# A change to a kernel

A Trainium2 kernel in raw Bass. Each change is traced through the code before it is run; then its result is given, and at the end why.

## The inputs

From the reference program:

~~~python
D_MODEL = 2048
BATCH = 1
SEQ = 256
DEPTH = 1
D_MIX = D_MODEL
DA_WIDTH = D_MIX // 2
DA_HEADS = 8
DA_V_DIM = DA_WIDTH // DA_HEADS
DA_HEAD_DIM = DA_V_DIM // 2
HG_WIDTH = D_MIX - DA_WIDTH
HG_HEADS = 8
HG_V_DIM = HG_WIDTH // HG_HEADS
HG_K_DIM = 128
HG_KEY_WIDTH = HG_HEADS * HG_K_DIM
HG_CHUNK = 64
SPLIT_SIZES = (DA_WIDTH, DA_WIDTH, DA_WIDTH, HG_KEY_WIDTH, HG_KEY_WIDTH, HG_WIDTH, HG_WIDTH)
D_IN = sum(SPLIT_SIZES)
Q_BLOCK = 128
NUM_BUCKETS = 32
MAX_DISTANCE = 128
N_MEM = 256
MEM_HEADS = 4
MEM_HEAD_DIM = D_MODEL // MEM_HEADS
D_FF = 5632
CONV_WIDTH = 3
EPS = 1e-6
CHUNK = 64
HEAD_DIM = 128
D_MIX_2 = D_MODEL
W_A = 6 * HEAD_DIM
W_B = 6 * HEAD_DIM
N_POOL_GROUPS = 4
POOL_WINDOWS = (2, 4, 8, 16)
G_C = HEAD_DIM
W_C = N_POOL_GROUPS * G_C
D_IN_TOT = 3 * W_A + 2 * W_B + W_C
K_SHORT = 3
K_CONFORMER = 31
K_FFN = 3
RMS_EPS = 1e-6
LN_EPS = 1e-5
_drawn_inputs = setup_inputs
def setup_inputs(seed=0):
    out = dict(first_inputs(seed))
    for name, value in second_inputs(seed + 1).items():
        if name != "x":
            out[name + "_2"] = value
    return out
def setup_inputs(seed=0):
    import zlib
    import numpy as np
    out = dict(_drawn_inputs(seed))
    spreads = {}
    factors = {'lam_q1': 8.0,
     'norm_mem_w': 4.077,
     'mem_kv_norm_w': 2.868,
     'conv_b': 3.121,
     'conv_b_bias_2': 6.047,
     'ln_b_bias_2': 8.0,
     'conv_ffn_bias_2': 7.009}
    for name, (base, spread) in spreads.items():
        noise = np.random.default_rng([zlib.crc32(name.encode()), seed]).standard_normal(out[name].shape)
        drawn = base * np.exp(spread * noise) if base else spread * noise
        out[name] = __import__('jax').numpy.asarray(drawn.astype(out[name].dtype))
    for name, factor in factors.items():
        out[name] = (out[name] * factor).astype(out[name].dtype)
    return out
~~~

## The kernel

This version passes the check below. Parts that the changes do not touch are left out, as marked.

~~~python
import concourse.bass as bass
from concourse import mybir
from contextlib import ExitStack, contextmanager
F32 = mybir.dt.float32
F32R = mybir.dt.float32r
U32 = mybir.dt.uint32
ALU = mybir.AluOpType
ACT = mybir.ActivationFunctionType
AX = mybir.AxisListType.X
P = 128
TOK = 256
DM = 2048
KT = DM // P
FF = 5632
FT = FF // P
HEADS = 8
CH = 64
# ... lines 18 to 20 left out
CONF_TAPS = 31
WB = 768
SLOTS = 4
CW = 1024
BANK = 512
# ... lines 26 to 28 left out
BIAS_SCALE = 8.0
# ... lines 30 to 32 left out
UPAD = 2
PPAD = 16
GPAD = CONF_TAPS - 1
# ... lines 36 to 48 left out
    for name, tiles, blocks, kt, token_major, reader in GEMMS:
        g = Gemm()
        g.name, g.tiles, g.blocks, g.kt, g.token_major, g.reader = name, tiles, blocks, kt, token_major, reader
        g.chunks = kt * tiles // 8
        g.first_chunk = chunk
        g.first_block = block
        g.banks = tiles // 2
        g.first_evac = evac[reader]
        g.before = found[GEMMS[len(found) - 1][0]] if found else None
# ... lines 58 to 60 left out
        g.end_chunk = chunk
        g.end_evac = evac[reader]
        found[name] = g
    return found, chunk
STATS = [("da_fm", 0), ("mem_k", 1), ("mem_q", 0), ("up", 1), ("conf", 0), ("up_2", 0), ("up_2", 1), ("down_2", 0)]
STD_END = [2, 4, 5, 6, 8, 9, 10, 11]
def sum_banks(gemms):
    return [3 + 4 * ((gemms[name].first_block + (n not in (3, 5, 6, 7))) % 2) for n, (name, _) in enumerate(STATS)]
# ... lines 69 to 75 stand in the diff
    for name, n, by_dve in GROUPS:
        ready[name], src[name] = r, s
# ... lines 78 to 85 stand in the diff
    ("conv_w", 3 * 2 * FT), ("conv_b", 2 * FT), ("conv_ffn_w_2", 3 * 2 * FT), ("conv_ffn_bias_2", 2 * FT),
    ("conv_a_w_2", 18), ("conv_b_w_2", 6 * CONF_TAPS), ("conv_b_bias_2", 6), ("ln_b_gain_2", 6),
    ("ln_b_bias_2", 6), ("pool_scale_2", 4), ("hg_lb_raw", 16), ("da_subln_w", 1), ("hg_norm_w", 1),
]
PCOL = {}
# ... lines 91 to 102 left out
def spread(ap, n):
    dims = [list(d) for d in ap.ap]
    return bass.AP(ap.tensor, ap.offset, [dims[0], [0, n]] + dims[1:])
# ... lines 106 to 108 left out
LEVELS, CARRY, NHG = 0, 7 * P, 7 * P + TOK
class Steps:
    def __init__(self, eng, sem, count=0):
        self.eng, self.sem, self.n, self.off = eng, sem, count, 0
    def inc(self, ins):
        ins.then_inc(self.sem, 1)
        self.n += 1
        return self.n + self.off
    def wait(self, value=None):
        self.eng.wait_ge(self.sem, self.n + self.off if value is None else value)
# ... lines 119 to 126 left out
def build(nc, A):
    GM, NCHUNK = plan()
    READY, SRC = group_plan()
    SUM_BANK = sum_banks(GM)
    ctx = ExitStack()
    with ctx:
        at = [16512]
# ... lines 134 to 141 left out
        def sem(name):
            return ctx.enter_context(nc.semaphore(name))
        raw = place("raw", [P, SLOTS, CW])
        w_hi = place("w_hi", [P, SLOTS, CW], F32R)
        w_lo = place("w_lo", [P, SLOTS, CW], F32R)
# ... lines 147 to 161 left out
        KB = 1024
# ... lines 163 to 172 left out
        hbuf = inside("hbuf", [P, 4, 2, TOK], 84 * KB)
# ... lines 174 to 176 left out
        bias = inside("bias", [P, HEADS, TOK], 56 * KB)
# ... lines 178 to 206 left out
        y_hi = inside("y_hi", [P, KT, TOK], 0, F32R)
        y_lo = inside("y_lo", [P, KT, TOK], 16 * KB, F32R)
        glu = inside("glu", [P, 6, GPAD + TOK], 32 * KB)
        acc = inside("acc", [P, 6, TOK], 39 * KB)
# ... lines 211 to 213 left out
        ya = inside("ya", [P, 2, TOK], 58 * KB)
# ... lines 215 to 218 left out
        lnz = inside("lnz", [P, 6, TOK], 77 * KB)
        yres = place("yres", [P, KT, 2, TOK], F32, offset=op_at)[:, :, 0]
        ps = ctx.enter_context(nc.psum_tensor("ps", [P, 8, BANK], F32))
        rel_dram = nc.dram_tensor("rel_dram", [HEADS, NREL], F32, kind="Internal").ap()
        def pc(name, i=0, n=1):
            return par[:, PCOL[name] + i:PCOL[name] + i + n]
        def cc(name, i=0, n=P):
            return con[:, CCOL[name] + i:CCOL[name] + i + n]
        ident, ones = cc("ident"), cc("ones")
        raw_loaded = [sem(f"raw_loaded{i}") for i in range(SLOTS)]
        params_loaded, consts_loaded, norm_loaded = sem("params_loaded"), sem("consts_loaded"), sem("norm_loaded")
        small_cleared = sem("small_cleared")
        x_loaded = [sem(f"x_loaded{j}") for j in range(KT // 2)]
        mem_loaded, pool_w_loaded = sem("mem_loaded"), sem("pool_w_loaded")
        table_loaded, rel_stored, rel_loaded = sem("table_loaded"), sem("rel_stored"), sem("rel_loaded")
# ... lines 234 to 240 stand in the diff
        dve_steps, act_steps = sem("dve_steps"), sem("act_steps")
        rel_sum, rel_copied, bias_flipped, bias_made = (sem(n) for n in ("rel_sum", "rel_copied", "bias_flipped", "bias_made"))
        lam_summed, lam_exped, lb_shifted, lb_exped = (sem(n) for n in ("lam_summed", "lam_exped", "lb_shifted", "lb_exped"))
        logits_done, negmax_done, probs_done, attn_done = (sem(n) for n in ("logits_done", "negmax_done", "probs_done", "attn_done"))
        attn_turned, attn_t_done, av_done, da_copied = (sem(n) for n in ("attn_turned", "attn_t_done", "av_done", "da_copied"))
        head_sq, head_mean, head_rstd = sem("head_sq"), sem("head_mean"), sem("head_rstd")
        gate_act, forget_made, log_made, cum_made = (sem(n) for n in ("gate_act", "forget_made", "log_made", "cum_made"))
        cum_exp, kdec_exp, kdec_made = sem("cum_exp"), sem("kdec_exp"), sem("kdec_made")
        kdec_turned, kdec_t_done, diff_made, diff_exp = (sem(n) for n in ("kdec_turned", "kdec_t_done", "diff_made", "diff_exp"))
        level_in, level_mm, level_kept = sem("level_in"), sem("level_mm"), sem("level_kept")
        outer_done, state_made, rec_done, rec_copied = (sem(n) for n in ("outer_done", "state_made", "rec_done", "rec_copied"))
        mlogits_done, mneg_done, mprobs_done, mnormed = (sem(n) for n in ("mlogits_done", "mneg_done", "mprobs_done", "mnormed"))
        mturned, mp_t_done, mpv_done = sem("mturned"), sem("mp_t_done"), sem("mpv_done")
        conv_read, silu_done = sem("conv_read"), sem("silu_done")
        first_kept, up_scaled, tap_made = sem("first_kept"), sem("up_scaled"), sem("tap_made")
# ... lines 256 to 263 stand in the diff
        HOSTS = ("hg_i", 0), ("hg_fm", 0), ("hg_fm", 1), ("hg_fm", 2)
        HOST_PE = [3, 5, 7, 9, 11, 13, 15]
        HOST_EW = [c + 2 for c in HOST_PE]
        def results(parity, i):
            return ps[:, 4 * parity + i].rearrange("p (a t) -> p a t", a=2)
        def run_product(eng, g, split, piece, first=None, extra=None, also=None, slots=None, loops=()):
            base = g.first_chunk // SLOTS
            per = g.chunks // SLOTS
            def one(b, parity):
                static = isinstance(b, int)
                for k in range(SLOTS, g.chunks + SLOTS):
                    if not (g.name == "down_2" and static and b == g.blocks - 1 and k >= g.chunks):
                        split(base + per * b + k // SLOTS, k % SLOTS)
                    if static and b == 0:
                        if first:
                            first(k)
                    else:
                        for i in ([k - SLOTS] if slots is None else slots.get(k, ())):
                            piece(b - 1, i, 1 - parity)
                    if also:
                        also(b, k)
                    if extra and static and b == g.blocks - 1:
                        extra(k)
            one(0, g.first_block % 2)
            last = g.blocks - 1 if extra or also else g.blocks
            pairs = (last - 1) // 2
            if pairs < 2 or also:
                pairs = 0
            if pairs:
                par0 = (g.first_block + 1) % 2
                with eng.Fori(0, pairs) as m:
                    with ExitStack() as inner:
                        for steps, count in loops:
                            inner.enter_context(steps.loop(m, pairs, 2 * count))
                        for d in range(2):
                            one(2 * m + (1 + d), (par0 + d) % 2)
            for b in range(1 + 2 * pairs, g.blocks):
                one(b, (g.first_block + b) % 2)
        def run_halves(eng, g, split, pieces, first, extra=None, loops=()):
# ... lines 303 to 315 left out
            pairs = (g.blocks - 2) // 2 if loops is not None else 0
# ... lines 317 to 332 left out
        def tail(g, piece, at=None):
# ... lines 334 to 338 left out
        def by_slot(fn, k0, pairs):
            def go(k):
                if 0 <= k - k0 < len(pairs):
                    fn(pairs[k - k0])
            return go
        def both(*fns):
            def go(k):
                for fn in fns:
                    fn(k)
            return go
        def at_slot(slot, fn):
            def go(k):
                if k == slot:
                    fn()
            return go
        def host_banks(host):
            return 4 * ((GM[host[0]].first_block + host[1] + 1) % 2)
        def memory_banks(turn):
            return host_banks(("mem_q", 1)) if turn == 0 else host_banks(("mem_o", 0))
        PAIRS_AT_ONCE = {4: (0, 1), 5: (2, 3)}
        MEM_PE = [2, 3, 4, 6, 7, 8, 10]
# ... lines 360 to 366 stand in the diff
            sp.dma_start(raw[:, 0], A["weights"][0]).then_inc(raw_loaded[0], 16)
            sp.dma_start(par[:, norm0], A["params"][:, norm0]).then_inc(norm_loaded, 16)
            for j in range(KT // 2):
                sp.dma_start(x[:, 2 * j:2 * j + 2], A["x"][:, 2 * j:2 * j + 2]).then_inc(x_loaded[j], 16)
                if 0 < j < SLOTS:
                    sp.dma_start(raw[:, j], A["weights"][j]).then_inc(raw_loaded[j], 16)
            def whole_chunks(first, end):
                with sp.Fori(first // SLOTS, end // SLOTS) as i:
                    for s in range(SLOTS):
                        sp.wait_ge(chunk_split, SLOTS * i + s - (SLOTS - 1))
                        sp.dma_start(raw[:, s], A["weights"][SLOTS * i + s]).then_inc(raw_loaded[s], 16)
            columns = A["weights"].rearrange("c p w -> p c w")
            def half_blocks(g):
                with sp.Fori(0, g.blocks // 2) as i:
                    for h in range(2):
                        for c in range(g.chunks):
# ... lines 383 to 385 left out
                            src = two[:, :, h * 512:(h + 1) * 512]
                            dst = raw[:, s].rearrange("p (c w) -> p c w", c=2)
                            sp.wait_ge(chunk_split, g.first_chunk + 2 * g.chunks * i + (n - (SLOTS - 1)))
                            sp.dma_start(dst, src).then_inc(raw_loaded[s], 16)
# ... lines 390 to 396 stand in the diff
        def _(pool):
            pool.wait_ge(x_loaded[1], 16)
            pool.dma_start(relb[0:33, :], A["rel_bias"]).then_inc(table_loaded, 16)
            pool.dma_start(onehot[:, :], A["onehot"]).then_inc(table_loaded, 16)
            pool.dma_start(flip[:, :], A["flip"]).then_inc(table_loaded, 16)
            pool.wait_ge(x_loaded[5], 16)
            rest = slice(PCOL["norm_mix_w"] + KT, NPAR)
            pool.dma_start(par[:, rest], A["params"][:, rest]).then_inc(params_loaded, 16)
            pool.dma_start(con[:, :], A["consts"]).then_inc(consts_loaded, 16)
            pool.dma_start(lam_in[:, :, :], A["lam"].partition_broadcast(P)).then_inc(consts_loaded, 16)
            steps = Steps(pool, pool_steps)
            TT = nc.gpsimd.tensor_tensor
# ... lines 409 to 449 left out
            pool.dma_start(hg_con[:, :], A["hg_consts"]).then_inc(hg_con_loaded, 16)
            pool.wait_ge(level_in, 6)
            pool.dma_start(x[:, :, :], A["x"]).then_inc(x_reloaded, 16)
            pool.wait_ge(operand_ready, READY["mix_h"] + 4)
            pool.dma_start(mem_x[:, :, :], A["mem"]).then_inc(mem_loaded, 16)
            sums(mem_x, once(mem_loaded))
            pool.wait_ge(std_ready, STD_END[1])
            sums(x, of_x(0))
            pool.wait_ge(std_ready, STD_END[2])
            sums(x, of_x(1))
            pool.wait_ge(operand_ready, READY["down"] + FT)
# ... lines 461 to 472 stand in the diff
            pool.wait_ge(std_ready, STD_END[5])
            sums(x, of_x(4))
            pool.wait_ge(operand_ready, READY["down_2"] + FT)
            half_sums(GM["down_2"].first_evac)
            for j in range(8):
                pool.wait_ge(x_updated, 8 * 5 + j + 1)
                pool.dma_start(A["out"][:, 2 * j:2 * j + 2], x[:, 2 * j:2 * j + 2]).then_inc(stored, 16)
            pool.wait_ge(stored, 8 * 16)
        @block.scalar
        def _(act):
            steps = Steps(act, act_steps)
            def split(u, s):
                act.wait_ge(raw_loaded[s], 16 * u + 16)
                if not isinstance(u, int) or u > 0:
                    act.wait_ge(chunk_used, SLOTS * u + (s - SLOTS + 1))
                nc.scalar.activation(w_hi[:, s], raw[:, s], ACT.Copy).then_inc(hi_rounded, 1)
            def read_out(ins):
                ins.then_inc(act_evac, 1)
            def block_done(g, b):
                act.wait_ge(chunk_used, g.first_chunk + g.chunks * b + g.chunks)
            def nothing(b, i, parity):
                pass
            def take_token_major(g, dst, slot):
                def piece(b, i, parity):
# ... lines 497 to 499 left out
                    read_out(nc.scalar.activation(dst(b, i), ps[:, 4 * parity + i], ACT.Copy,
                                                  scale=small[:, 56 + 2 * slot + i // 2:57 + 2 * slot + i // 2]))
                return piece
            def root(n, by_token=False):
# ... lines 504 to 506 left out
                if by_token:
                    nc.scalar.activation(small[:, 56 + 2 * slot:58 + 2 * slot], ps[:, SUM_BANK[n], TOK:TOK + 2], ACT.Sqrt,
                                         scale=1.0 / DM, bias=cc("eps", 0, 1)).then_inc(std_ready, 1)
            def round_pair(j, src, col, ready):
                ready(j)
                for e in range(2):
                    ins = nc.scalar.activation(op_hi[:, 2 * j + e], src[:, 2 * j + e], ACT.Copy, scale=col(2 * j + e))
# ... lines 514 to 648 left out
            def memory_attention(turn, t):
                bank0 = memory_banks(turn)
                if t < 4:
                    item = 4 * turn + t
                    act.wait_ge(mneg_done, item + 1)
                    nc.scalar.activation(mp[:, item % 2], ps[:, bank0, 0:TOK], ACT.Exp, scale=M_SCALE,
                                         bias=small[:, 8 + item % 2:9 + item % 2],
# ... lines 656 to 674 left out
            def feed_forward(g, gd, turn, n, w, bname):
# ... lines 676 to 682 left out
                def taps(b, kind):
# ... lines 684 to 689 left out
                    for t in range(4):
                        ins = nc.scalar.activation(buf[:, t], up[:, t, UPAD:UPAD + TOK], ACT.Identity,
                                                   scale=par[:, bass.ds(PCOL[w] + 4 * FT + kind * FT + t + 4 * b, 1)],
                                                   bias=par[:, bass.ds(PCOL[bname] + kind * FT + t + 4 * b, 1)])
# ... lines 694 to 716 left out
            def two_roots():
                root(4)
                act.wait_ge(second_square, 1)
                nc.scalar.activation(rstd[:, 1], rstd[:, 1], ACT.Sqrt, scale=1.0 / DM, bias=cc("eps", 0, 1)).then_inc(std_ready, 1)
            def conf_gate(b):
                act.wait_ge(dve_evac, GM["conf"].first_evac + 2 * b + 2)
                nc.scalar.activation(ub[:, 1], ub[:, 1], ACT.Sigmoid).then_inc(conf_gated, 1)
            def beside_conf(b, k):
                if (b, k) == (1, 6):
# ... lines 726 to 744 stand in the diff
            def pool_out():
                act.wait_ge(pool_mixed, 1)
                for i in range(4):
                    steps.inc(nc.scalar.activation(pa[:, i, PPAD:PPAD + TOK], ps[:, 3 + 4 * (i // 2), (i % 2) * TOK:(i % 2 + 1) * TOK], ACT.Copy,
                                                   scale=pc("pool_scale_2", i)))
                for j in range(2):
# ... lines 751 to 778 stand in the diff
                        block_done(g, b)
                    read_out(nc.scalar.activation(yres[:, 8 * b + 2 * i:8 * b + 2 * i + 2], results(parity, i), ACT.Copy))
                return piece
            def last_y(g, turn):
                piece, parity = take_y(g), (g.first_block + 1) % 2
                block_done(g, 1)
                for i in range(4):
                    nc.scalar.activation(hbuf[:, i], results(parity, i), ACT.Square).then_inc(y_squared, 1)
                for i in range(4):
# ... lines 788 to 794 stand in the diff
            gate = feed_forward(GM["up_2"], GM["down_2"], 1, 6, "conv_ffn_w_2", "conv_ffn_bias_2")
            run_halves(act, GM["up_2"], split, gate, by_slot(up_2_pair, SLOTS, range(4, 8)))
            run_product(act, GM["down_2"], split, take_y(GM["down_2"]), last_pieces(GM["up_2"], gate), slots=y_slots)
            last_y(GM["down_2"], 1)
        @block.vector
        def _(dve):
            steps = Steps(dve, dve_steps)
            upd = Steps(dve, x_updated)
            STT = nc.vector.scalar_tensor_tensor
            TT = nc.vector.tensor_tensor
            TS = nc.vector.tensor_scalar
            def split(u, s):
                dve.wait_ge(hi_rounded, SLOTS * u + (s + 1))
                TT(w_lo[:, s], raw[:, s], w_hi[:, s].bitcast(F32), ALU.subtract).then_inc(chunk_split, 1)
            def nothing(b, i, parity):
                pass
            def block_done(g, b):
                dve.wait_ge(chunk_used, g.first_chunk + g.chunks * b + g.chunks)
# ... lines 813 to 834 left out
            def rest_of(hi, lo, src, q):
                dve.wait_ge(operand_hi, q + 1)
                TT(lo, src, hi.bitcast(F32), ALU.subtract).then_inc(operand_ready, 1)
            def low_pair(stage, src, col):
                def go(j):
                    dve.wait_ge(operand_hi, READY[stage] + j + 1)
                    for e in range(2):
                        t = 2 * j + e
                        ins = STT(op_lo[:, t], src[:, t], col(t), op_hi[:, t].bitcast(F32), ALU.mult, ALU.subtract)
# ... lines 844 to 1087 left out
            def feed_forward(g, gd, turn, n, w, bname):
# ... lines 1089 to 1100 left out
                def conv(b, kind, tap):
# ... lines 1102 to 1104 left out
                    for t in range(4):
                        if tap == 0:
                            steps.wait(ts[t])
                        ins = STT(buf[:, t], up[:, t, tap:tap + TOK], col(tap, kind, t, b), buf[:, t], ALU.mult, ALU.add)
# ... lines 1109 to 1112 left out
                def product(b):
                    dve.wait_ge(silu_done, turn * g.blocks // 2 + b + 1)
                    dve.wait_ge(conv_read, read0 + 2 * b + 2)
                    TT(cv[:, :], cg[:, :], cv[:, :], ALU.mult).then_inc(operand_src, 4)
# ... lines 1117 to 1143 left out
            def add_two(b, kind, k, parity):
# ... lines 1145 to 1149 left out
                at = 8 * b + 4 * kind + 2 * i
# ... lines 1151 to 1172 left out
            def conf_out(b):
                g = GM["conf"]
                block_done(g, b)
                if b:
                    dve.wait_ge(conf_used, b)
                for i in range(2):
                    scale_out(ub[:, i], (g.first_block + b) % 2, i, 1)
# ... lines 1180 to 1208 stand in the diff
                if (b, k) in CONF_AT:
                    conf_out(b - 1)
                if (b, k - 1) in CONF_AT:
                    conf_glu(b - 1)
                if (b == 1 and k > 9) or (b == 2 and k > 5):
                    some_taps(4)
            run_product(dve, GM["conf"], split, nothing, also=beside_conf,
# ... lines 1216 to 1223 stand in the diff
                steps.inc(TT(pad(dst, n, 0), pad(src, n, 0), pad(src, n, 1 << n), ALU.add))
                steps.wait()
            def pool_means():
                for n in range(4):
# ... lines 1228 to 1231 left out
                for n in range(4):
                    s = (pa if n % 2 == 0 else pb)[:, n, PPAD:PPAD + TOK]
                    ins = TT(s, s, px[:, n, PPAD:PPAD + TOK], ALU.subtract)
                ins.then_inc(pool_made, 1)
            def gated_out(b):
                g = GM["gated"]
                block_done(g, b)
                if b:
                    dve.wait_ge(operand_src, SRC["gated"] + b)
                for i in range(3):
                    scale_out(ua[:, i], (g.first_block + b) % 2, i, 1)
            def gated_conv(b):
                dve.wait_ge(dve_evac, GM["gated"].first_evac + 3 * b + 3)
                t = steps.inc(TT(cvp[:, :, UPAD:UPAD + TOK], ua[:, 1], ua[:, 2], ALU.mult))
# ... lines 1246 to 1252 stand in the diff
                    for e in range(2):
                        steps.wait(ts[e])
                        ts[e] = steps.inc(STT(ya[:, e], cvp[:, e, tap:tap + TOK], pc("conv_a_w_2", 6 * tap + 2 * b + e), ya[:, e], ALU.mult, ALU.add))
# ... lines 1256 to 1262 stand in the diff
                for e in range(2):
                    ins = STT(x[:, 2 * j + e], x[:, 2 * j + e], pc("final_norm_w", 2 * j + e), rstd[:, 0], ALU.mult, ALU.mult)
# ... lines 1265 to 1278 stand in the diff
                        take(GM["pool"], lambda b, i: px[:, 2 * i:2 * i + 2, PPAD:PPAD + TOK], 1)(0, 0, GM["pool"].first_block % 2)
                        take(GM["pool"], lambda b, i: px[:, 2 * i:2 * i + 2, PPAD:PPAD + TOK], 1)(0, 1, GM["pool"].first_block % 2)
                    if k == 5:
                        dve.wait_ge(dve_evac, GM["pool"].end_evac)
# ... lines 1283 to 1290 left out
                if b == 1:
                    if k == 5:
                        gated_conv(0)
                    if k == 6:
                        for j in range(2):
                            rest_of(y_hi[:, 2 * j:2 * j + 2], y_lo[:, 2 * j:2 * j + 2], pa[:, 2 * j:2 * j + 2, PPAD:PPAD + TOK], READY["pool"] + j)
                    if k == 9:
                        gated_low(0)
# ... lines 1299 to 1317 stand in the diff
                    if j >= 4:
                        upd.wait(upd.n - 3)
                    for e in range(2):
                        steps.inc(STT(hbuf[:, j % 4, e], yres[:, 2 * j + e], pc(name, 2 * j + e), rstd[:, 0], ALU.mult, ALU.mult))
                    steps.wait()
                    t = x[:, 2 * j:2 * j + 2]
# ... lines 1324 to 1331 stand in the diff
            for j in range(5):
                if j < 4:
                    add_norm(j)
                if j:
# ... lines 1336 to 1343 left out
                add_norm(j)
        @block.tensor
        def _(pe):
            def mm(out, lhsT, rhs, start, stop):
# ... lines 1348 to 1354 stand in the diff
                            past, pb_ = order[g.first_block + b - 2]
                            pe.wait_ge(evacs[past.reader], past.first_evac + past.banks * (pb_ + 1))
                    else:
                        pe.wait_ge(evacs[g.reader], g.first_evac + g.banks * b - g.banks)
                    for c in range(g.chunks):
                        if at:
                            at(b, c)
                        s = c % SLOTS
# ... lines 1363 to 1369 stand in the diff
                                for half in range(2):
                                    out = ps[:, 4 * parity + 2 * tok + half]
                                    cs = slice(half * BANK, (half + 1) * BANK)
                                    mm(out, hi[:, c, ts], w_hi[:, s, cs], c == 0, False)
                                    mm(out, hi[:, c, ts], w_lo[:, s, cs], False, False)
                                for half in range(2):
                                    out = ps[:, 4 * parity + 2 * tok + half]
                                    cs = slice(half * BANK, (half + 1) * BANK)
                                    last = mm(out, lo[:, c, ts], w_hi[:, s, cs], False, c == g.chunks - 1)
# ... lines 1379 to 1389 stand in the diff
                    one(b, (g.first_block + b) % 2)
                pairs = (g.blocks - peeled) // 2
                if pairs < 2:
                    pairs = 0
# ... lines 1394 to 1399 left out
            def product_halves(g, both, ready, at=None, peeled=2):
                def one(b, parity):
# ... lines 1402 to 1407 left out
                    for c in range(g.chunks):
# ... lines 1409 to 1411 left out
                        pe.wait_ge(chunk_split, g.first_chunk + g.chunks * b + (c + 1))
                        if static and b == 0:
                            pe.wait_ge(operand_ready, ready(2 * c + 1))
                        for j in range(8):
                            k, t = divmod(8 * c + j, 4)
                            cs = slice(j * P, (j + 1) * P)
# ... lines 1418 to 1422 left out
                pairs = (g.blocks - peeled) // 2
# ... lines 1424 to 1427 left out
            def sums(n, by_token=False, weighted=False):
                pe.wait_ge(sums_ready, n + 1)
                bank = SUM_BANK[n]
# ... lines 1431 to 1440 left out
            def beside(n, by_token=False, more=None):
                def at(b, c):
# ... lines 1443 to 1618 left out
            def beside_mem_o(b, c):
                if (b, c) == (0, 0):
                    pe.wait_ge(operand_ready, READY["mem_o"] + 4)
# ... lines 1622 to 1626 left out
            def beside_up(g, n):
                def at(b, c):
# ... lines 1629 to 1635 left out
            product_halves(GM["down"], gu, each("down"), None, 4)
            def pool_mix():
                pe.wait_ge(pool_made, 1)
                pe.wait_ge(pool_w_loaded, 16)
# ... lines 1640 to 1674 stand in the diff
                for e in range(2):
                    mm(ps[:, bank, 0:TOK], ones, sumsq[:, e], e == 0, False)
                for i in range(4):
                    pe.wait_ge(y_squared, 4 * turn + i + 1)
# ... lines 1679 to 1698 left out
def _constants():
# ... lines 1700 to 1705 left out
    levels, half = [], CH // 2
# ... lines 1707 to 1719 left out
def kernel(**inputs):
# ... lines 1721 to 1727 left out
    weights = [_tiles(part(i)) for i in (0, 1, 2, 5, 4, 3, 6)]
# ... lines 1729 to 1733 left out
    conf, pool = 3 * WB, 5 * WB
# ... lines 1735 to 1757 left out
    feed, A = {}, {}
    for n, v in arrays.items():
        feed[f"in_{n}"] = np.ascontiguousarray(v)
        A[n] = nc.dram_tensor(f"in_{n}", v.shape, mybir.dt.from_np(v.dtype), kind="ExternalInput").ap()
# ... lines 1762 to 1766 left out
~~~

## The check

Each version is built for the chip and then run in the instruction-level simulator with its race detector on. The run must end, and the outputs must be finite and agree with the reference within bounds. A version can fail by a data race, a semaphore race, a deadlock, NaN or inf, wrong values, a read of memory that it has not written, or a refusal by the build. The simulator fills memory that was never written with NaN and refuses most reads of bytes that still belong to an earlier tile. The race detector takes semaphore waits and drains, with what follows from them, as order. Queue order serves between TensorE's matmuls and transposes, except in the row-tile case below; on another engine it does not order a compute instruction's write after an earlier compute instruction's read, whatever the distance. It also counts as data races, when nothing orders them, two engines on one PSUM bank and 32-partition quadrant, reads included; two matmuls from different row tiles of one tiling mode into one bank and quadrant; and two Pool instructions in which different Q7 cores both read or both write the same 16 partitions, the cores being counted from each operand's start partition. A wait on an engine's compute instruction covers its earlier compute instructions. Most reads of SBUF or PSUM bytes last written under another tensor's name are refused, padding included.

## Change 1, to the kernel above

~~~diff
--- before.py
+++ after.py
@@ -69,7 +69,7 @@
 GROUPS = [
     ("in", 8, False), ("mix_a", 4, True), ("mix_h", 4, True), ("mem", 8, False), ("mem_q", 8, False),
     ("mem_o", 8, False), ("up", 8, False), ("down", FT, True), ("in_2", 8, False),
-    ("pool", 2, False), ("gated", 1, True), ("conf", 3, False), ("gated_on", 2, True), ("up_2", 8, False), ("down_2", FT, True),
+    ("pool", 2, False), ("gated", 3, True), ("conf", 3, False), ("up_2", 8, False), ("down_2", FT, True),
 ]
 def group_plan():
     ready, src, r, s = {}, {}, 0, 0
@@ -78,8 +78,7 @@
         r += n
         s += n if by_dve else 0
     return ready, src
-def gated_group(of, b):
-    return of["gated"] if b == 0 else of["gated_on"] + b - 1
+OUT_2_ROWS = [0, 1, 2, 3, 10, 11, 12, 13, 14, 15, 4, 5, 6, 7, 8, 9]
 PARAMS = [
     ("norm_mix_w", KT), ("norm_mem_w", KT), ("mem_kv_norm_w", KT), ("norm_ffn_w", KT), ("final_norm_w", KT),
     ("norm_mix_pre_2", KT), ("norm_mix_post_2", KT), ("norm_ffn_pre_2", KT), ("norm_ffn_post_2", KT),
@@ -234,7 +233,7 @@
         hi_rounded, chunk_split, chunk_used = sem("hi_rounded"), sem("chunk_split"), sem("chunk_used")
         act_evac, dve_evac, x_updated = sem("act_evac"), sem("dve_evac"), sem("x_updated")
         hg_con_loaded, pool_steps, sums_ready = sem("hg_con_loaded"), sem("pool_steps"), sem("sums_ready")
-        w_pair_made, taps_shared, y_squared, y_sq_used = (sem(n) for n in ("w_pair_made", "taps_shared", "y_squared", "y_sq_used"))
+        w_pair_made, first_taps, y_squared, y_sq_used = (sem(n) for n in ("w_pair_made", "first_taps", "y_squared", "y_sq_used"))
         root_ready, sum_done, second_square, conf_gated = (sem(n) for n in ("root_ready", "sum_done", "second_square", "conf_gated"))
         operand_src, operand_hi, operand_ready = sem("operand_src"), sem("operand_hi"), sem("operand_ready")
         std_ready = sem("std_ready")
@@ -256,8 +255,7 @@
         conf_used, pool_made, pool_mixed = (sem(n) for n in ("conf_used", "pool_made", "pool_mixed"))
         ln_src, ln_mean, ln_centred, ln_sq, ln_var, ln_std, ln_scaled, ln_read = (
             sem(n) for n in ("ln_src", "ln_mean", "ln_centred", "ln_sq", "ln_var", "ln_std", "ln_scaled", "ln_read"))
-        shared_ready, stored = sem("shared_ready"), sem("stored")
-        shared_added, kk_ready, x_reloaded = sem("shared_added"), sem("kk_ready"), sem("x_reloaded")
+        stored, kk_ready, x_reloaded = sem("stored"), sem("kk_ready"), sem("x_reloaded")
         block = ctx.enter_context(nc.Block())
         def attention_steps(slots):
             return {k: t for t, k in enumerate(slots)}
@@ -360,7 +358,8 @@
         MEM_EW = [4, 5, 6, 8, 9, 10, 12]
         M_SCALE = float(MHT * P) ** -0.5
         CONF_AT = ((1, 8), (2, 4))
-        LN_BANKS = (3, 7)
+        LN_BANK = 3 + 4 * ((GM["out_2"].first_block + 1) % 2)
+        LN_MEAN, LN_VAR = slice(0, TOK), slice(TOK, 2 * TOK)
         @block.sync
         def _(sp):
             norm0 = slice(PCOL["norm_mix_w"], PCOL["norm_mix_w"] + KT)
@@ -390,7 +389,12 @@
             whole_chunks(SLOTS, GM["up"].first_chunk)
             half_blocks(GM["up"])
             half_blocks(GM["down"])
-            whole_chunks(GM["down"].end_chunk, GM["up_2"].first_chunk)
+            whole_chunks(GM["down"].end_chunk, GM["out_2"].first_chunk)
+            for b in range(2):
+                for c, row in enumerate(OUT_2_ROWS):
+                    n = GM["out_2"].first_chunk + KT * b + c
+                    sp.wait_ge(chunk_split, n - (SLOTS - 1))
+                    sp.dma_start(raw[:, n % SLOTS], A["weights"][GM["out_2"].first_chunk + KT * b + row]).then_inc(raw_loaded[n % SLOTS], 16)
             half_blocks(GM["up_2"])
             whole_chunks(GM["up_2"].end_chunk, NCHUNK)
         @block.gpsimd
@@ -461,12 +465,6 @@
             sums(x, of_x(2), weighted=True)
             pool.wait_ge(chunk_used, GM["down"].end_chunk)
             pool.dma_start(pw[:, :, :], A["pool_w"]).then_inc(pool_w_loaded, 16)
-            pool.wait_ge(taps_shared, 2)
-            for tap in range(1, CONF_TAPS):
-                pool.wait_ge(shared_ready, tap)
-                if tap > 1:
-                    pool.wait_ge(shared_added, tap - 1)
-                TT(acc[:, 4:6], acc[:, 4:6], hbuf[:, tap % 4], ALU.add).then_inc(shared_added, 1)
             pool.wait_ge(std_ready, STD_END[4])
             half_sums = lambda first: sums(yres, lambda j: pool.wait_ge(act_evac, first + j + 1), 4)
             half_sums(GM["out_2"].first_evac)
@@ -726,19 +724,14 @@
                     two_roots()
                 if (b, k) in CONF_AT:
                     conf_gate(b - 1)
+                if (b, k - 2) in CONF_AT:
+                    first_tap(b - 1)
+            def first_tap(pair):
+                act.wait_ge(conf_used, pair + 1)
+                for i in (2 * pair, 2 * pair + 1):
+                    nc.scalar.activation(acc[:, i], glu[:, i, 0:TOK], ACT.Identity, scale=pc("conv_b_w_2", i), bias=pc("conv_b_bias_2", i)).then_inc(first_taps, 1)
             run_product(act, GM["conf"], split, nothing, by_slot(in_2_pair, SLOTS + 1, range(6, 8)), also=beside_conf)
-            shared = list(range(1, CONF_TAPS))
-            def shared_taps(n):
-                for tap in shared[:n]:
-                    if tap == 1:
-                        act.wait_ge(conf_used, 3)
-                    if tap > 4:
-                        act.wait_ge(shared_added, tap - 4)
-                    for e in range(2):
-                        ins = nc.scalar.activation(hbuf[:, tap % 4, e], glu[:, 4 + e, tap:tap + TOK], ACT.Copy, scale=pc("conv_b_w_2", 6 * tap + 4 + e))
-                    ins.then_inc(shared_ready, 1)
-                del shared[:n]
-            run_product(act, GM["pool"], split, nothing, both(at_slot(SLOTS, lambda: conf_gate(2)), lambda k: shared_taps(2) if k > 6 else None))
+            run_product(act, GM["pool"], split, nothing, both(at_slot(SLOTS, lambda: conf_gate(2)), at_slot(SLOTS + 2, lambda: first_tap(2))))
             def gated_hi(b):
                 act.wait_ge(operand_src, SRC["gated"] + b + 1)
                 nc.scalar.activation(y_hi[:, 10 + 2 * b:12 + 2 * b], ya[:, :, :], ACT.Copy).then_inc(operand_hi, 1)
@@ -751,28 +744,27 @@
                     steps.wait(steps.n - 2 + 2 * j)
                     nc.scalar.activation(y_hi[:, 2 * j:2 * j + 2], pa[:, 2 * j:2 * j + 2, PPAD:PPAD + TOK], ACT.Copy).then_inc(operand_hi, 1)
             def beside_gated(b, k):
-                shared_taps(2)
                 if (b, k) == (1, 5):
                     pool_out()
                 if (b, k) == (1, 8):
                     gated_hi(0)
-                if (b, k) == (2, 9):
-                    act.wait_ge(ln_centred, 1)
-                    nc.scalar.activation(lnz[:, :, :], acc[:, :, :], ACT.Square).then_inc(ln_sq, 1)
-                if (b, k) == (2, 11):
-                    act.wait_ge(ln_var, 1)
-                    nc.scalar.activation(hbuf[:, 0, 1], ps[:, LN_BANKS[1], 0:TOK], ACT.Sqrt, scale=1.0 / WB, bias=cc("eps", 1, 1)).then_inc(ln_std, 1)
-                if (b, k) == (2, 13):
-                    act.wait_ge(ln_scaled, 1)
-                    for i in range(6):
-                        steps.inc(nc.scalar.activation(lnz[:, i], acc[:, i], ACT.Silu, scale=pc("ln_b_gain_2", i), bias=pc("ln_b_bias_2", i)))
-                if (b, k) == (2, 14):
-                    for j in range(3):
-                        steps.wait(steps.n - 4 + 2 * j)
-                        nc.scalar.activation(y_hi[:, 4 + 2 * j:6 + 2 * j], lnz[:, 2 * j:2 * j + 2], ACT.Copy).then_inc(operand_hi, 1)
-                if (b, k) == (2, 15):
+                if (b, k) == (2, 7):
                     gated_hi(1)
             run_product(act, GM["gated"], split, nothing, also=beside_gated)
+            def ln_square():
+                for j in range(3):
+                    act.wait_ge(ln_centred, j + 1)
+                    nc.scalar.activation(lnz[:, 2 * j:2 * j + 2], acc[:, 2 * j:2 * j + 2], ACT.Square).then_inc(ln_sq, 1)
+            def ln_root():
+                act.wait_ge(ln_var, 1)
+                nc.scalar.activation(hbuf[:, 0, 1], ps[:, LN_BANK, LN_VAR], ACT.Sqrt, scale=1.0 / WB, bias=cc("eps", 1, 1)).then_inc(ln_std, 1)
+            def ln_silu():
+                for j in range(3):
+                    act.wait_ge(ln_scaled, j + 1)
+                    for i in (2 * j, 2 * j + 1):
+                        steps.inc(nc.scalar.activation(lnz[:, i], acc[:, i], ACT.Silu, scale=pc("ln_b_gain_2", i), bias=pc("ln_b_bias_2", i)))
+                    steps.wait()
+                    nc.scalar.activation(y_hi[:, 4 + 2 * j:6 + 2 * j], lnz[:, 2 * j:2 * j + 2], ACT.Copy).then_inc(operand_hi, 1)
             def take_y(g):
                 def piece(b, i, parity):
                     if i == 0:
@@ -788,7 +780,8 @@
                     piece(1, i, parity)
                 root(5 + 2 * turn)
             y_slots = {SLOTS + i: (i,) for i in range(4)}
-            run_product(act, GM["out_2"], split, take_y(GM["out_2"]), at_slot(6, lambda: gated_hi(2)), slots=y_slots)
+            run_product(act, GM["out_2"], split, take_y(GM["out_2"]),
+                        both(at_slot(6, lambda: gated_hi(2)), at_slot(10, ln_square), at_slot(11, ln_root), at_slot(12, ln_silu)), slots=y_slots)
             last_y(GM["out_2"], 0)
             for j in range(4):
                 up_2_pair(j)
@@ -1180,29 +1173,20 @@
             def conf_glu(b):
                 dve.wait_ge(conf_gated, b + 1)
                 TT(glu[:, 2 * b:2 * b + 2, GPAD:GPAD + TOK], ub[:, 0], ub[:, 1], ALU.mult).then_inc(conf_used, 1)
-            def tap_of(tap, i):
-                w = pc("conv_b_w_2", 6 * tap + i)
-                if tap == 0:
-                    return TS(acc[:, i], glu[:, i, 0:TOK], w, pc("conv_b_bias_2", i), ALU.mult, ALU.add)
-                return STT(acc[:, i], glu[:, i, tap:tap + TOK], w, acc[:, i], ALU.mult, ALU.add)
-            todo = [(pair, tap, 2 * pair + e) for pair in range(2) for tap in range(CONF_TAPS) for e in range(2)]
+            todo = [(pair, tap, 2 * pair + e) for pair in range(3) for tap in range(1, CONF_TAPS) for e in range(2)]
             tap_done = {}
             def some_taps(n):
                 for pair, tap, i in todo[:n]:
-                    if tap == 0:
-                        dve.wait_ge(conf_used, pair + 1)
+                    if tap == 1:
+                        dve.wait_ge(first_taps, i + 1)
                     else:
                         steps.wait(tap_done[i])
-                    ins = tap_of(tap, i)
+                    ins = STT(acc[:, i], glu[:, i, tap:tap + TOK], pc("conv_b_w_2", 6 * tap + i), acc[:, i], ALU.mult, ALU.add)
                     if tap < CONF_TAPS - 1:
                         tap_done[i] = steps.inc(ins)
                     else:
                         ins.then_inc(ln_src, 1)
                 del todo[:n]
-            def share_taps():
-                dve.wait_ge(conf_used, 3)
-                for i in (4, 5):
-                    tap_of(0, i).then_inc(taps_shared, 1)
             def beside_conf(b, k):
                 if (b, k) == (1, 6):
                     two_roots()
@@ -1216,8 +1200,8 @@
                         first=both(last_pieces(GM["down"], add_two), by_slot(in_2_pair, SLOTS + 1, range(6, 8)),
                                    at_slot(10, margins)))
             run_product(dve, GM["pool"], split, nothing,
-                        both(at_slot(SLOTS, lambda: conf_out(2)), at_slot(SLOTS + 1, lambda: conf_glu(2)), at_slot(SLOTS + 2, share_taps),
-                             lambda k: some_taps(4) if k > 6 else None))
+                        both(at_slot(SLOTS, lambda: conf_out(2)), at_slot(SLOTS + 1, lambda: conf_glu(2)),
+                             lambda k: some_taps(4) if k > 5 else None))
             pad = lambda buf, lo, back: buf[:, lo:4, PPAD - back:PPAD - back + TOK]
             def window_sums(n):
                 src, dst = (px, pa, pb, pa)[n], (pa, pb, pa, pb)[n]
@@ -1246,7 +1230,7 @@
                 steps.wait(t)
                 ts = []
                 if b:
-                    dve.wait_ge(operand_ready, gated_group(READY, b - 1) + 1)
+                    dve.wait_ge(operand_ready, READY["gated"] + b)
                 for e in range(2):
                     ts.append(steps.inc(TS(ya[:, e], cvp[:, e, 2:2 + TOK], pc("conv_a_w_2", 12 + 2 * b + e), None, ALU.mult)))
                 for tap in (1, 0):
@@ -1256,7 +1240,7 @@
                 steps.wait()
                 TT(ya[:, :, :], ya[:, :, :], ua[:, 0], ALU.mult).then_inc(operand_src, 1)
             def gated_low(b):
-                rest_of(y_hi[:, 10 + 2 * b:12 + 2 * b], y_lo[:, 10 + 2 * b:12 + 2 * b], ya[:, :, :], gated_group(READY, b))
+                rest_of(y_hi[:, 10 + 2 * b:12 + 2 * b], y_lo[:, 10 + 2 * b:12 + 2 * b], ya[:, :, :], READY["gated"] + b)
             def final_norm_pair(j):
                 if j == 0:
                     dve.wait_ge(operand_ready, READY["in_2"] + 8)
@@ -1265,14 +1249,20 @@
                 upd.inc(ins)
             def ln_centre():
                 dve.wait_ge(ln_mean, 1)
-                steps.inc(TS(hbuf[:, 0, 0], ps[:, LN_BANKS[0], 0:TOK], 1.0 / WB, None, ALU.mult))
-                steps.wait()
-                TT(acc[:, :, :], acc[:, :, :], spread(hbuf[:, 0, 0], 6), ALU.subtract).then_inc(ln_centred, 1)
+                for j in range(3):
+                    t = acc[:, 2 * j:2 * j + 2]
+                    STT(t, spread(ps[:, LN_BANK, LN_MEAN], 2), -1.0 / WB, t, ALU.mult, ALU.add).then_inc(ln_centred, 1)
             def ln_scale():
                 dve.wait_ge(ln_std, 1)
                 steps.inc(nc.vector.reciprocal(hbuf[:, 0, 1], hbuf[:, 0, 1]))
                 steps.wait()
-                TT(acc[:, :, :], acc[:, :, :], spread(hbuf[:, 0, 1], 6), ALU.mult).then_inc(ln_scaled, 1)
+                for j in range(3):
+                    t = acc[:, 2 * j:2 * j + 2]
+                    dve.wait_ge(ln_sq, j + 1)
+                    TT(t, t, spread(hbuf[:, 0, 1], 2), ALU.mult).then_inc(ln_scaled, 1)
+            def ln_low():
+                for j in range(3):
+                    rest_of(y_hi[:, 4 + 2 * j:6 + 2 * j], y_lo[:, 4 + 2 * j:6 + 2 * j], lnz[:, 2 * j:2 * j + 2], READY["conf"] + j)
             def beside_gated(b, k):
                 if b == 0:
                     if k == 4:
@@ -1299,19 +1289,12 @@
                     if k > 6:
                         some_taps(4)
                 if b == 2:
-                    if k < 7:
-                        some_taps(3)
-                    if k == 7:
-                        some_taps(len(todo))
+                    if k == 5:
+                        gated_conv(1)
                     if k == 8:
-                        ln_centre()
-                    if k == 9:
-                        gated_conv(1)
-                    if k == 12:
-                        ln_scale()
-                    if k == 15:
-                        for j in range(3):
-                            rest_of(y_hi[:, 4 + 2 * j:6 + 2 * j], y_lo[:, 4 + 2 * j:6 + 2 * j], lnz[:, 2 * j:2 * j + 2], READY["conf"] + j)
+                        gated_low(1)
+                    if k > 5:
+                        some_taps(4)
             run_product(dve, GM["gated"], split, nothing, also=beside_gated)
             def y_to_x(name):
                 def go(j):
@@ -1324,8 +1307,10 @@
                     upd.inc(TT(t, hbuf[:, j % 4], t, ALU.add))
                 return go
             run_product(dve, GM["out_2"], split, nothing,
-                        both(at_slot(SLOTS, lambda: gated_out(2)), at_slot(SLOTS, lambda: gated_low(1)), at_slot(SLOTS + 1, lambda: gated_conv(2)), at_slot(SLOTS + 3, lambda: gated_low(2)),
-                             by_slot(final_norm_pair, 9, range(8))))
+                        both(at_slot(SLOTS, lambda: gated_out(2)), at_slot(SLOTS + 1, lambda: gated_conv(2)), at_slot(SLOTS + 3, lambda: gated_low(2)),
+                             lambda k: some_taps(4) if k < 10 else None, at_slot(10, ln_centre), at_slot(12, ln_scale), at_slot(13, ln_low),
+                             by_slot(final_norm_pair, 12, range(8))))
+            assert not todo
             add_norm = y_to_x("norm_mix_post_2")
             upd.wait()
             inverse_root(5)
@@ -1348,7 +1333,7 @@
                 return nc.tensor.matmul(out, lhsT, rhs, start=start, stop=stop, skip_group_check=True)
             evacs = {"act": act_evac, "dve": dve_evac, "x": x_updated}
             order = [(g, b) for g in GM.values() for b in range(g.blocks)]
-            def product(g, hi, lo, ready, at=None):
+            def product(g, hi, lo, ready, at=None, rows=None):
                 def one(b, parity):
                     if isinstance(b, int):
                         if g.first_block + b >= 2:
@@ -1363,7 +1348,7 @@
                         pe.wait_ge(chunk_split, g.first_chunk + g.chunks * b + (c + 1))
                         if isinstance(b, int) and b == 0:
                             last_k = min(g.kt - 1, (8 * c + 7) // g.tiles)
-                            pe.wait_ge(operand_ready, ready(last_k))
+                            pe.wait_ge(operand_ready, ready(rows[last_k] if rows else last_k))
                         if g.token_major:
                             for tok in range(2):
                                 ts = slice(tok * P, (tok + 1) * P)
@@ -1379,11 +1364,13 @@
                         else:
                             for j in range(8):
                                 k, t = divmod(8 * c + j, g.tiles)
+                                first_row, last_row = k == 0, k == g.kt - 1
+                                k = rows[k] if rows else k
                                 out = ps[:, 4 * parity + t // 2, (t % 2) * TOK:(t % 2 + 1) * TOK]
                                 cs = slice(j * P, (j + 1) * P)
-                                mm(out, w_hi[:, s, cs], hi[:, k], k == 0 and t % 2 == 0, False)
+                                mm(out, w_hi[:, s, cs], hi[:, k], first_row and t % 2 == 0, False)
                                 mm(out, w_hi[:, s, cs], lo[:, k], False, False)
-                                last = mm(out, w_lo[:, s, cs], hi[:, k], False, k == g.kt - 1)
+                                last = mm(out, w_lo[:, s, cs], hi[:, k], False, last_row)
                         last.then_inc(chunk_used, 1)
                 peeled = min(2, g.blocks)
                 for b in range(peeled):
@@ -1640,35 +1627,38 @@
                 for n in range(4):
                     last = mm(ps[:, 3 + 4 * (n // 2), (n % 2) * TOK:(n % 2 + 1) * TOK], pw[:, n], (pa if n % 2 == 0 else pb)[:, n, PPAD:PPAD + TOK], True, True)
                 last.then_inc(pool_mixed, 1)
-            def ln_sums(src, bank, done):
-                for i in range(6):
-                    last = mm(ps[:, bank, 0:TOK], ones, src[:, i], i == 0, i == 5)
-                last.then_inc(done, 1)
+            def ln_sums(src, half, pairs, done):
+                for j in pairs:
+                    pe.wait_ge(*((ln_src, 2 * j + 2) if src is acc else (ln_sq, j + 1)))
+                    for i in (2 * j, 2 * j + 1):
+                        last = mm(ps[:, LN_BANK, half], ones, src[:, i], i == 0, i == 5)
+                    if j == 2:
+                        last.then_inc(done, 1)
             def beside_conf(b, c):
                 if (b, c) == (1, 4):
                     sums(4, weighted=True)
             def beside_gated(b, c):
                 if (b, c) == (1, 1):
                     pool_mix()
-                if (b, c) == (2, 6):
+            def beside_out_2(b, c):
+                if (b, c) == (0, 6):
                     pe.wait_ge(operand_hi, READY["pool"] + 2)
-                    pe.wait_ge(ln_src, 4)
-                    pe.wait_ge(shared_added, CONF_TAPS - 1)
-                    ln_sums(acc, LN_BANKS[0], ln_mean)
-                if (b, c) == (2, 9):
-                    pe.wait_ge(ln_sq, 1)
-                    ln_sums(lnz, LN_BANKS[1], ln_var)
-            def beside_out_2(b, c):
-                if (b, c) == (0, 0):
-                    pe.wait_ge(ln_scaled, 1)
+                    ln_sums(acc, LN_MEAN, (0, 1), ln_mean)
+                if (b, c) == (0, 8):
+                    ln_sums(acc, LN_MEAN, (2,), ln_mean)
+                if (b, c) == (0, 9):
+                    pe.wait_ge(ln_centred, 3)
+                    ln_sums(lnz, LN_VAR, (0, 1, 2), ln_var)
+                if (b, c) == (1, 0):
+                    pe.wait_ge(ln_std, 1)
             product(GM["conf"], op_hi, op_lo, halves("in_2"), beside_conf)
             product(GM["pool"], op_hi, op_lo, halves("in_2"))
             product(GM["gated"], op_hi, op_lo, halves("in_2"), beside_gated)
             def mixed(k):
                 if k < 4:
                     return READY["pool"] + k // 2 + 1
-                return READY["conf"] + (k - 4) // 2 + 1 if k < 10 else gated_group(READY, (k - 10) // 2) + 1 if k >= 12 else READY["conf"] + 3
-            product(GM["out_2"], y_hi, y_lo, mixed, beside_out_2)
+                return READY["conf"] + (k - 4) // 2 + 1 if k < 10 else READY["gated"] + (k - 10) // 2 + 1
+            product(GM["out_2"], y_hi, y_lo, mixed, beside_out_2, OUT_2_ROWS)
             def last_sums(n, turn):
                 pe.wait_ge(sums_ready, n + 1)
                 bank = SUM_BANK[n]
~~~

### Trace

1. Hunks in order.
- GROUPS: order becomes pool 2, gated 3, conf 3. With R = READY["pool"]: gated = R+2, conf = R+5, up_2 = R+8 as before. SRC totals unchanged.
- `gated_group` goes; OUT_2_ROWS permutes the 16 k-rows.
- Semaphores: `first_taps` new; `taps_shared`, `shared_ready`, `shared_added` gone.
- LN_BANK: one bank, columns 0:256 mean, 256:512 variance.
- SP: out_2 weight chunks load in permuted order.
- Pool: shared tap adds removed.
- ACT: `first_tap` writes `acc`; layer norm moves into out_2 slots 10, 11, 12; `gated_hi(1)` moves to (2,7).
- DVE: taps 1..30 for three pairs; `ln_centre`, `ln_scale`, `ln_low` at slots 10, 12, 13; `final_norm_pair` from slot 12.
- PE: `rows` in `product`; `ln_sums` beside out_2 at c = 6, 8, 9.

2. Does `assert not todo` hold? todo has 3·30·2 = 180 entries. The passing slots (2,15) imply 12 chunks per conf and gated block, k = 4..15. Conf: b=1, k=10..15 gives 24; b=2, k=6..15 gives 40; total 64. Pool has 4 output tiles, 8 chunks, k = 4..11: k>5 gives 24, total 88. Gated b=0 lines are left out. Gated b=1, k=7..15 gives 36; b=2, k=6..15 gives 40; out_2 k=4..9 gives 24. Without b=0 the sum is 188, above 180: the list empties by k=9.

3. Does a tap wait come before its producer? `first_taps` 1, 2: ACT (1,10) waits conf_used ≥ 1, raised by `conf_glu(0)` at DVE (1,9); DVE waits at (1,10) after its split, and ACT (1,10) needs nothing later from DVE. Pair 1: `first_tap(1)` at ACT (2,6); entry 60 is reached at DVE (2,15). Pair 2: `first_tap(2)` at pool k=6 waits conf_used ≥ 3 from DVE pool k=5. Entry 120 before that? Only 88 are issued by the end of pool. No cycle. `tap == 1` waits first_taps ≥ i+1, so each `acc[:, i]` is written by ACT before DVE reads it, in order i = 0..5.

4. Are the margins of `glu` written before ACT reads `glu[:, i, 0:TOK]`? `at_slot(10, margins)` runs on DVE in conf block 0, ahead of the `conf_glu` whose conf_used ACT waits on; a wait on an engine's compute instruction covers its earlier compute instructions. The earlier owners of `acc` bytes are left out; ACT's write follows the same conf_used wait that guarded the old DVE write, so it inherits that DVE history.

5. Operand counts. operand_hi order on ACT: pool R+1, R+2 at (1,5); gated0 R+3 at (1,8); gated1 R+4 at (2,7); gated2 R+5 at out_2 k=6; ln R+6..R+8 at k=12. `rest_of` waits q+1: gated b waits R+3+b, `ln_low` R+6+j. operand_ready on DVE follows the same order: (1,6), (1,9), (2,8), out_2 k=7, k=13. `gated_conv(1)` at (2,5) waits R+3, met by `gated_low(0)`; `gated_conv(2)` waits R+4. The (2,4) call of `gated_out(1)` is in the left-out lines 1283 to 1290.

6. Row permutation. out_2 has 16 chunks per block, 8 tiles, so k = c. Chunk c carries weights row OUT_2_ROWS[c] and PE reads `hi[:, rows[k]]`. `mixed`: c=4 row 10 needs R+3; c=6 row 12 R+4; c=8 row 14 R+5; c=10 row 4 R+6; c=15 row 9 R+8. Start and stop flags use the unpermuted k. The slot is n % 4 and raw_loaded counts one load per slot per round, as in `whole_chunks`. The products match.

7. Deadlock in out_2 block 0? Slot k splits chunk k; ACT's split of chunk k waits for chunk k−4 used. PE c=6 needs ln_src 4; c=8 needs ln_src 6, issued by DVE k ≤ 9, which needs chunk 5 used. DVE k=10 (chunk 6 used) waits ln_mean, raised before chunk 8's matmuls. PE c=8 needs chunk 8 split and R+5 from k=7: both earlier. PE c=9 waits ln_centred 3, ln_sq from ACT k=10. ACT k=11 needs chunk 7 used, then ln_var. ACT k=12 needs chunk 8 used, waits ln_scaled from DVE k=12, whose split needs ACT's split 12, already issued. DVE k=13 needs chunk 9 used, which needs no ln operand; PE c=10 then gets R+6. Every wait finds its producer.

8. Is LN_BANK free? It is bank 3 of the other parity, last gated block's parity. `gated_out` reads `range(3)`, banks 0..2 of that half, so bank 3 holds no gated result. `pool_mix` used banks 3 and 7; `pe.wait_ge(operand_hi, READY["pool"] + 2)` at c=6 covers ACT's reads in `pool_out`. Block 1 of out_2 writes this bank; `pe.wait_ge(ln_std, 1)` covers ACT's read, and ln_centred 3 at c=9 covers DVE's.

9. Two groups in one bank. The Trainium skill, "PSUM — Partial Sum Buffer", states that a first matmul clears the written-bits of the whole bank, not the data. The mean group spans c=6 and c=8 with only other-parity matmuls between; it closes before the variance group starts. The variance start at c=9 follows `pe.wait_ge(ln_centred, 3)`, so DVE is out of the bank. ACT's read follows ln_var, after all PE and DVE accesses. No two engines meet.

10. Operands. The STT in `ln_centre` has one PSUM input, spread to [P, 2, 256], and `acc` in SBUF; that page allows one PSUM tensor input. It computes acc − sum/768. Identity with pointer scale and bias is the form `taps` uses with fp32 [P,1] columns; `pc("conv_b_w_2", i)` is tap 0.

11. Hazards on `acc`, `lnz`, `hbuf`. Centring writes after ln_mean, which covers PE's reads and, through ln_src, the last taps. `ln_scale` writes pair j after ln_sq ≥ j+1, covering the Square read and ln_centred. Silu overwrites `lnz` after ln_scaled, which follows ln_std and ln_var, so PE's reads and the Squares are done. `steps.wait()` orders Silu before the copy. `hbuf[:, 0, 1]`: written by ACT after ln_var, rewritten in `last_y` after chunk_used, which follows R+8 and so ln_scaled.

12. `final_norm_pair` at k=12..19 gives j=0..7, and k ends at 19. `upd.wait()` follows. Removed blocks took `pool.wait_ge(taps_shared, 2)` and shared waits; Pool's next work waits std_ready, act_evac. The old `ln_scaled` wait at (0,0) freed banks 3 and 7; block 0's bank 3 is now freed by pool_out, covered through operand_ready R+1, since those copies follow `steps.wait` on pool_out; the block-start evac wait on `gated_out(1)` also follows DVE's `rest_of` at R+2.

13. Weighing. No fault was found on the printed lines. The riskiest new access is the variance matmul into the bank DVE reads, closed by `pe.wait_ge(ln_centred, 3)`. Remaining risk lies in left-out gated lines and buffer overlaps, as a possible data race. The forecast is a pass.

Verdict before the run: it passes the check (chance of passing: 77 in 100).

### Result

The version passed the check. It also gave the right result on a Trainium2 chip.

## Why change 1 passed

A near version failed with a data race:

~~~text
PsumBankConflict: PSUM bank conflict (core 0): PE WRITE(ps) and the earlier DVE READ(ps) both use PSUM bank 7, partitions 0-31, and nothing orders them: the earlier instruction is DVE instruction #1532 and engine PE is only synchronized with DVE instructions through #1530.
[cut]
~~~

From that version to this one:

~~~diff
--- before.py
+++ after.py
@@ -1648,8 +1648,8 @@
                     ln_sums(acc, LN_MEAN, (2,), ln_mean)
                 if (b, c) == (0, 9):
+                    pe.wait_ge(ln_centred, 3)
                     ln_sums(lnz, LN_VAR, (0, 1, 2), ln_var)
                 if (b, c) == (1, 0):
                     pe.wait_ge(ln_std, 1)
-                    pe.wait_ge(ln_centred, 3)
             product(GM["conf"], op_hi, op_lo, halves("in_2"), beside_conf)
             product(GM["pool"], op_hi, op_lo, halves("in_2"))
~~~

The weakest place was LN_BANK, which after the change holds both layer-norm sums: LN_MEAN in columns 0:256, LN_VAR in 256:512. The earlier kernel kept them apart with `LN_BANKS = (3, 7)`.

DVE's `ln_centre` reads the mean in three STT instructions, one per pair. `ln_sums(lnz, LN_VAR, (0, 1, 2), ln_var)` waits only `ln_sq` ≥ j+1 per pair, and ACT's Square j follows `ln_centred` ≥ j+1. So the first variance matmul is ordered after the first STT alone. `pe.wait_ge(ln_centred, 3)` at `(0, 9)` covers all three.

In the near version that wait stood at `(1, 0)`, after the variance matmuls. The message shows PE writing bank 7, partitions 0-31, synchronized with DVE through #1530, against a DVE read #1532. It does not name them; likely #1530 is the first STT and #1532 a later one.

The deciding rule is in the Trainium skill, "PSUM — Partial Sum Buffer": two engines on one bank and quadrant collide even at disjoint columns, raising an error and corrupting reads. The message agrees with it. The near version on a chip: not run. This version also gave the right result on a chip.

The trace in hindsight. Step 9 decided it, naming `pe.wait_ge(ln_centred, 3)` as what takes DVE out of the bank before the variance group; step 13 ranked that access riskiest, and the near version's conflict confirms it. Steps 2 and 3 are false in their counts. `GM["conf"].first_evac + 2 * b + 2` shows two evacuations per conf block, so by `g.banks = tiles // 2` and `g.chunks = kt * tiles // 8` a conf block has 4 tiles and 8 chunks, k = 4..11, not 12 chunks. Conf then issues 32 taps and 56 stand at the end of pool, not 64 and 88; entry 60 is reached after pool, not at (2,15). Without gated b=0 the sum is 156, below 180, so `assert not todo` rests on at least 24 taps issued in the left-out gated lines. Step 3's conclusion of no cycle stands, and R+3 to R+8 are as stated.

Step 2 inferred its chunk counts, since the GEMMS table is left out; its 12 chunks hold for gated (three evacuations per block) and its 8 for pool. Steps 4, 5 and 12 rested on left-out lines: earlier owners of `acc` and the `gated_out(1)` call. The pass settles `assert not todo`, the deadlock question and the buffer-overlap doubt.

To carry over. When a change moves two results into different columns of one PSUM bank and another engine is to read the first before the second is written, check that the first matmul of the second group waits for the last such read; a per-piece wait chain covers only the reads up to that piece.
